# A change to a kernel

A Trainium2 kernel in raw Bass for eight cores. Each change is traced through the code before it is run; then its result is given, and at the end why.

## The inputs

From the reference program:

~~~python
D_MODEL = 2048
BATCH = 2
SEQ = 8192
DEPTH = 1
HEAD_DIM = 128
BLOCK = 128
EPS = 1e-6
DIL_PATTERNS = ((128, 1), (512, 4), (2048, 16))
N_GROUPS = len(DIL_PATTERNS)
A_HEADS_PER_GROUP = 8
A_HEADS = N_GROUPS * A_HEADS_PER_GROUP
A_WIDTH = A_HEADS * HEAD_DIM
A_OUT = A_HEADS_PER_GROUP * HEAD_DIM
B_Q_HEADS = 16
B_KV_HEADS = 2
B_GROUP = B_Q_HEADS // B_KV_HEADS
B_WINDOW = 128
B_Q_WIDTH = B_Q_HEADS * HEAD_DIM
B_KV_WIDTH = B_KV_HEADS * HEAD_DIM
D_FF = 4 * D_MODEL
N_ATTN_HEADS = B_Q_HEADS + A_HEADS
OFF_QA = 0
OFF_KA = OFF_QA + A_WIDTH
OFF_VA = OFF_KA + A_WIDTH
OFF_QB = OFF_VA + A_WIDTH
OFF_KB = OFF_QB + B_Q_WIDTH
OFF_VB = OFF_KB + B_KV_WIDTH
OFF_GA = OFF_VB + B_KV_WIDTH
OFF_GB = OFF_GA + D_MODEL
IN_COLS = OFF_GB + D_MODEL
kernel_name = "hybrid_dilated_swa_sink_gated_block"
def setup_inputs(seed: int = 0) -> dict:
    key = jax.random.key(seed)
    ks = jax.random.split(key, 15)
    f32 = jnp.float32
    def w(k, shape, fan_in):
        return jax.random.normal(k, shape, f32) * (fan_in ** -0.5)
    def gain(k, shape):
        return 1.0 + 0.1 * jax.random.normal(k, shape, f32)
    return {
        "x": jax.random.normal(ks[0], (BATCH, SEQ, D_MODEL), f32),
        "norm1_g": gain(ks[1], (DEPTH, D_MODEL)),
        "w_in": w(ks[2], (DEPTH, D_MODEL, IN_COLS), D_MODEL),
        "q_norm_a": gain(ks[3], (DEPTH, HEAD_DIM)),
        "k_norm_a": gain(ks[4], (DEPTH, HEAD_DIM)),
        "q_norm_b": gain(ks[5], (DEPTH, HEAD_DIM)),
        "k_norm_b": gain(ks[6], (DEPTH, HEAD_DIM)),
        "sinks_b": 0.5 * jax.random.normal(ks[7], (DEPTH, B_Q_HEADS), f32),
        "w_branch_a": w(ks[8], (DEPTH, A_OUT, D_MODEL), A_OUT),
        "w_branch_b": w(ks[9], (DEPTH, B_Q_WIDTH, D_MODEL), B_Q_WIDTH),
        "w_out": w(ks[10], (DEPTH, D_MODEL, D_MODEL), D_MODEL),
        "norm2_g": gain(ks[11], (DEPTH, D_MODEL)),
        "w_ff1": w(ks[12], (DEPTH, D_MODEL, D_FF), D_MODEL),
        "w_ff2": w(ks[13], (DEPTH, D_FF, D_MODEL), D_FF),
    }
~~~

## The kernel

This version passes the check below. Parts that the changes do not touch are left out, as marked.

~~~python
import math
from contextlib import ExitStack
from dataclasses import dataclass
import numpy as np
import ml_dtypes
import concourse.bass as bass
import concourse.mybir as mybir
from concourse.bass_utils import run_bass_kernel_spmd
F32 = mybir.dt.float32
BF16 = mybir.dt.bfloat16
AF = mybir.ActivationFunctionType
ALU = mybir.AluOpType
D = 2048
NCH = 16
TOWN = 2048
TEXT = 4096
DFF = 8192
EPS = 1e-6
NEG = -1.0e9
N_CORES = 8
OFF_QA, OFF_KA, OFF_VA, OFF_QB, OFF_KB, OFF_VB, OFF_GA, OFF_GB = 0, 3072, 6144, 9216, 11264, 11520, 11776, 13824
IN_COLS = 15872
class Grp:
    def __init__(self, name, d, halo, nheads):
        self.name, self.d, self.halo, self.nheads = name, d, halo, nheads
        self.start = TOWN - halo
        self.L = (halo + TOWN) // d
        self.Lq = TOWN // d
        self.nb = self.Lq // 128 + 1
        self.nblk = d * self.nb
        self.ktot = halo + TOWN
# ... lines 32 to 34 left out
GB = Grp("b", 1, 128, 2)
AGRPS = [GA0, GA1, GA2]
def alibi_slopes():
    i = np.arange(1, 41, dtype=np.float32)
    return (2.0 ** (-8.0 * i / 40)).astype(np.float32)
NPIECE = 84
KPIECE = 52
NV = {"a0": 8, "a1": 8, "a2": 8, "b": 2}
STEPS, NG, TAIL, LEAD = 160, 128, 16, 8
def gate_steps():
    weight = [4 if s % 20 in range(4, 12) else 3 for s in range(STEPS)]
    total, done, acc, out = sum(weight), 0, 0, []
    for x in weight:
        acc += x
        want = acc * (NG - TAIL - LEAD) // total
        out.append(want - done)
        done = want
    return out
class Area:
    def __init__(self, nc, base, limit):
        self.nc, self.base, self.limit, self.n = nc, base, limit, 0
    def at(self, name, shape, dtype, off):
        nbytes = int(np.prod(shape[1:])) * (4 if dtype == F32 else 2)
        assert off % 32 == 0 and self.base + off + nbytes <= self.limit, (name, off, nbytes)
        self.n += 1
        return self.nc.alloc_sbuf_tensor_at(f"{name}_{self.n}", list(shape), dtype, offset=self.base + off)
def ap_of(t):
    return t if isinstance(t, bass.AP) else t[:]
def custom_ap(base_ap, extra_off, dims):
    a = ap_of(base_ap)
    return bass.AP(a.tensor, a.offset + extra_off, [list(a.ap[0])] + [list(x) for x in dims])
class Q:
    def __init__(self, eng):
        self.eng, self.seen = eng, {}
    def wait_ge(self, sem, value):
        if self.seen.get(sem.name, 0) < value:
            self.seen[sem.name] = value
            self.eng.wait_ge(sem, value)
# ... lines 73 to 94 left out
    def __init__(self, n, limits):
        self.free, self.usable, self.limits = list(range(n)), set(range(n)), limits
        self.of, self.use, self.next = {}, {}, 0
        self.total = [0] * 16
# ... lines 99 to 112 left out
NOST = 6
class Plan:
    def __init__(self):
# ... lines 116 to 126 left out
        self.gz_stored = [[] for _ in range(32)]
        self.slot_done = {}
        self.slot_last = {}
        self.upto = KPIECE
# ... lines 131 to 133 left out
        self.v_stored = {}
        self.nk = 0
    def add(self, kind, **kw):
        it = Item(kind, **kw)
        self.order.append(it)
        return it
    def load(self, upto=KPIECE):
        for p in self.slots.fill(upto):
            s = self.slots.of[p]
            self.add("wload", i=p, stage=s, n=self.slots.use[p], mm=self.slot_done.get(s, ()))
    def release(self, pieces, mm):
        for p, ev in zip(pieces, mm):
            s = self.slots.of[p]
            self.slot_done[s] = ev
            self.slot_last[s] = len(self.order)
            if s in self.slots.usable:
                self.slots.free.append(s)
        self.load(self.upto)
    def main_bank(self):
        b = self.main % self.ring
        self.main += 1
        return b
    def flush(self):
        while self.pending:
            it = self.pending.pop(0)
            if it.kind == "ep":
                lo, cnt = self.sum_ring
                b = lo + self.nsum % cnt
                self.nsum += 1
                it.sum_bank, it.sum_free = b, self.bank_free[b]
                self.bank_free[b] = ("f_ln", it.n)
            self.order.append(it)
# ... lines 166 to 168 left out
        it = Item("val", n=self.nv, g=g, i=blk, pieces=pieces, ncols=ncols, col0=col0, bank=bank, t0=t0,
                  bank_free=self.bank_free[bank], stage=s, stage_use=self.stage_uses[s])
# ... lines 171 to 180 left out
    def proj(self, piece, t0, n, dst, **kw):
        self.nf += 1
        b = self.main_bank()
        it = Item("proj", n=self.nf, pieces=(piece,), t0=t0, ncols=n, bank=b, bank_free=self.bank_free[b],
                  job=dst, **kw)
        self.order.append(it)
        self.flush()
        self.add("proj2", job=it)
        self.bank_free[b] = ("f_out", self.nf)
        self.pending.append(Item("ep", n=self.nf, job=it))
# ... lines 191 to 195 left out
        it = Item("gate", n=self.ng, i=i // 4, j=i % 4, pieces=(piece,), bank=b, bank_free=self.bank_free[b],
                  stage=s, stage_use=self.z_uses[s])
# ... lines 198 to 208 left out
    def put_out(self, it, idx):
        s = self.no % NOST
        self.no += 1
        it.stage, it.stage_use, it.pieces = s, self.o_uses[s], (idx,)
        self.o_uses[s] += 1
        self.o_stored[idx].append((s, 16 * self.o_uses[s]))
    def add_pv(self, st):
        g, h, _, is_b, slot, _ = UNITS[st // 4]
        it = self.add("pv", i=st // 4, j=st % 4, n=st)
        if is_b:
            self.put_out(it, slot)
        return [(h, c) for c in range(4)] if g is GA2 and st % 4 == 3 else []
    def add_fin(self, h, c):
        self.put_out(self.add("fin", i=h, j=c), h)
    def build(self):
        self.norm_stage()
        self.key_stage()
        self.tail = Tail(self)
        self.attention_stage()
        self.tail.tail_slots(self)
    def norm_stage(self):
        self.load(4)
# ... lines 231 to 233 left out
        def va(sl, j):
            nonlocal vb
            self.values(GA2, j, tuple(4 * sl + i for i in range(4)), 512, 512 * sl, vb % 4)
            vb += 1
        def tr(j):
            for half in range(2):
                b = 4 + (2 * j + half) % 4
                self.add("tr", i=j, j=half, bank=b, bank_free=self.bank_free[b])
                self.bank_free[b] = ("x_tc1", j + 1) if half else ("x_tc0", j + 1)
# ... lines 243 to 257 left out
        for s, ev in ((8, ("x_norm", 32)), (9, ("x_norm", 32)), (10, ("x_tr", 64))):
            self.slot_done[s] = ev
        self.load()
        for j in range(28, 32):
# ... lines 262 to 264 left out
    def halo_head(self, g, h, piece):
        s = self.nk % 2
        self.nk += 1
        for t in range(0, g.halo, 512):
            self.proj(piece, g.start + t, min(512, g.halo), ("k", g, s, t), first=t == 0, stage_use=self.k_uses[s])
        self.k_uses[s] += 1
        self.k_stored[g.name, h] = (s, 16 * self.k_uses[s])
        self.pending.append(Item("kstore", n=self.nf, g=g, i=h, stage=s))
        self.release((piece,), [("f_mm", self.nf)])
# ... lines 274 to 296 left out
                    gk, h = heads.pop(0)
                    self.cols.append(("c", OFF_KA + (1024 if gk is GA1 else 0) + 128 * h, 0))
                    self.halo_head(gk, h, pc)
                    pc += 1
                if nblock % 5 == 3 and ncomb < 12:
                    self.add("tcomb", i=ncomb)
                    ncomb += 1
            self.v_stored[g.name] = list(self.stage_uses)
            self.release(pieces, [("v_mm", self.nv)] * len(pieces))
        self.values_done = ("v_mm", self.nv)
        for gk, h in heads:
            self.halo_head(gk, h, pc)
            self.cols.append(("c", OFF_KB + 128 * h, 0))
            pc += 1
        self.flush()
        self.halo_done = ("f_mm", self.nf)
        for x in range(4):
            self.add("tcomb", i=12 + x)
        assert ncomb == 12 and pc == KPIECE
        self.nf_halo = self.nf
    def attention_stage(self):
        nk = self.tail.nk
        f0 = self.nf_halo
        self.key_banks = list(self.bank_free)
        self.v_total, self.k_total = list(self.stage_uses), list(self.k_uses)
        for q in range(nk):
            self.add("kquad", i=q)
        for u in range(3):
            self.add("qload", i=u)
        for g in (GA0, GA1, GA2, GB):
            self.add("kload", g=g, i=0)
            self.add("vload", g=g, i=0)
        self.add("restore")
        self.add("esx")
        self.ring, self.z_slots = 4, 6
        self.bank_free = [("f_out", f0 + 4 * nk - 4)] * 3 + [("f_out", f0 + 4 * nk)] * 3 + [("f_ln", f0 + 4 * nk)] * 2
        self.attn_free = list(self.bank_free)
        old = self.slots
        self.slots = Slots(7, {})
        self.slots.of, self.slots.use, self.slots.next = old.of, old.use, KPIECE
        self.slots.free = [6, 0, 1, 2, 3, 4, 5]
        self.key_total = list(old.total)
        self.slots.total = [old.total[k] + self.tail.key_uses[k] if k < TSLOT else old.total[k] for k in range(16)]
        for s in range(6):
            self.slot_done[s] = ("prod", self.tail.prod[nk - 1, "P4"])
        self.upto = NPIECE
        self.load(NPIECE)
        def job(i):
            p = KPIECE + i // 4
            self.gate(i, p)
            if i % 4 == 3:
                self.release((p,), [("g_mm", self.ng)])
        per_step = gate_steps()
        ng = 0
        for i in range(LEAD):
            if i in (1, 2):
                self.add("kend", i=i - 1)
            elif i in (3, 4):
                self.add("prep", i=i - 3)
            job(i)
            ng += 1
        fin = []
        for st in range(STEPS):
            u, f = divmod(st, 4)
            self.add("scores", i=u, j=f, n=st)
            if st > 0:
                fin += self.add_pv(st - 1)
            if fin:
                self.add_fin(*fin.pop(0))
            if f == 1 and u >= 1:
                if u + 1 < NU:
                    self.add("prep", i=u + 1)
                g, h, _, is_b, _, bj = UNITS[u - 1]
                if u + 2 < NU:
                    self.add("qload", i=u + 2, n=u)
                if not is_b and h < 7:
                    self.add("kload", g=g, i=h + 1, n=u)
                    self.add("vload", g=g, i=h + 1, n=u)
                elif is_b and bj == 7:
                    self.add("kload", g=GB, i=1, n=u)
                    self.add("vload", g=GB, i=1, n=u)
            for _ in range(per_step[st]):
                job(ng)
                ng += 1
        self.add_pv(STEPS - 1)
        for h, c in fin:
            self.add_fin(h, c)
        self.add("oload")
        for i in range(ng, NG):
            if i == NG - 8:
                self.add("tload")
            if i == NG - 6:
                self.add("ocomb")
            if i == NG - 3:
                self.add("tsum")
            job(i)
        assert self.slots.next == NPIECE
TSLOT = 12
PAIRS = []
for i_ in range(4):
    for g_ in (GA2, GA0, GA1):
        PAIRS.append(("k", g_, (2 * i_, 2 * i_ + 1)))
PAIRS.append(("k", GB, (0, 1)))
for i_ in range(4):
    h_ = 2 * i_
    PAIRS += [("q", GA0, (5 * h_, 5 * h_ + 5)), ("q", GB, (5 * h_ + 3, 5 * h_ + 4)), ("q", GA1, (5 * h_ + 1, 5 * h_ + 6)),
              ("q", GB, (5 * h_ + 8, 5 * h_ + 9)), ("q", GA2, (5 * h_ + 2, 5 * h_ + 7))]
NKQ = 2 * len(PAIRS)
B11, B21, B22, T1, T2, T3, T4 = range(7)
PRODUCT = {"P1": (0, "A11", B11, True), "P2": (0, "A12", B21, False), "P6": (1, "S2", T2, True),
           "P7": (1, "A21", T3, False), "P4": (1, "A22", T4, False), "P5": (2, "S1", T1, True),
           "P3": (2, "S4", B22, False)}
BRANCH = {"a11": (6, "Wa0", 0), "a12": (7, "Wa0", 1), "a21": (6, "Wa1", 0), "a22": (7, "Wa1", 1)}
QUARTER = {"11": (0, 0), "12": (0, 1), "21": (1, 0), "22": (1, 1)}
@dataclass
class Quad:
    i: int
    p: int
    kind: str
    n: int
    s: int
    kd: int
    ke: int
    ku: int
    ka: int
    kc: int
    src: int
class Tail:
    def __init__(self, plan):
        self.quads = [Quad(i, i % 2, "K", i // 2, 0, 0, 0, 0, 0, 0, 0) for i in range(NKQ)]
        self.nk = NKQ
        nd = ne = nu = na = ncb = 0
        for p in range(2):
# ... lines 430 to 439 left out
        self.ws = [4 * (q.i // 2) if q.kind == "K" else 2 * NKQ + 4 * (q.i - NKQ) for q in self.quads]
        self.prod, nprod = {}, 0
        for q in self.quads:
            for i, name in self.products(q):
                if name[0] != "s":
                    nprod += 1
                    self.prod[i, name] = nprod
        self.slot, self.slot_use, self.slot_free = {}, {}, {}
        old = sorted(range(TSLOT // 2), key=lambda s: plan.slot_last[s])
        self.key_uses = self.assign(self.quads[:NKQ], [2 * s + x for s in old for x in range(2)])
        self.key_first = dict(plan.slot_done)
    def tail_slots(self, plan):
        old = sorted(range(TSLOT // 2), key=lambda s: plan.slot_last[s])
        self.assign(self.quads[NKQ:], [2 * s + x for s in old for x in range(2)])
    def assign(self, quads, first):
        freed = []
        for q in quads:
            for i, name in self.products(q):
                at = self.quads[i]
                if name in PRODUCT and (at.kind != "K" or at.p):
                    freed.append((i, PRODUCT[name][1], self.prod[i, name]))
                elif name in ("a12", "a22"):
                    freed.append((i, BRANCH[name][1], self.prod[i, name]))
        uses, n = [0] * TSLOT, 0
        for q in quads:
# ... lines 465 to 482 left out
    def blocks(self, q):
        return ["A21", "A22", "A11", "A12"] + (["Wa0", "Wa1"] if q.kind == "D" else [])
    def products(self, q):
        if q.kind == "K":
            names = [(q.i, "P1")]
            if q.i:
                names += [(q.i - 1, "P4"), (q.i - 1, "s22")]
# ... lines 490 to 492 left out
            return names + ([(q.i, "P4")] if q.i == NKQ - 1 else [])
        names = [(q.i, "P1")]
        if q.i > NKQ and self.quads[q.i - 1].kind != "D":
            names.append((q.i - 1, "P4"))
# ... lines 497 to 501 left out
def area_of(n):
    return (n + 6) % 8
SLOPES = alibi_slopes()
UNITS = []
# ... lines 506 to 510 left out
NU = len(UNITS)
def attn_blocks(g, f):
    if g.d == 1:
        return [(128 * (4 * f + j), 4 * f + j, 4 * f + j + 1, 4 * f + j, 4 * f + j + 1) for j in range(4)]
    if g.d == 4:
        return [(512 * f + 128 * j, 3 + 4 * f + j if j else f, 4 + 4 * f + j, 5 * f + j, 5 * f + j + 1)
                for j in range(4)]
    return [(128 * r, r, 16 + r, r, 16 + r) for r in range(4 * f, 4 * f + 4)]
def count_steps(kind_of):
    seen, out = {}, []
    for st in range(STEPS):
        k = kind_of(st)
        seen[k] = seen.get(k, 0) + 1
        out.append((k, seen[k]))
    return out
def step_kind(st):
    g = UNITS[st // 4][0]
    return "b" if g is GB else "a0" if g is GA0 else "a12"
STEP_N = count_steps(step_kind)
OUT_FREE = {"b": "o_b", "a0": "o_a0", "a12": "o_add"}
SUM_FREE = {"b": "r_ln", "a0": "d_copy", "a12": "d_add"}
def build_program():
    nc = bass.Bass("TRN2", target_bir_lowering=False, dynamic_dma_scratch_size=4096)
    def dram(name, shape, dt, kind):
        return nc.dram_tensor(name, list(shape), dt, kind=kind).ap()
# ... lines 536 to 563 left out
    order = plan.order
    tail = plan.tail
    quads = tail.quads
    psum = [nc.alloc_psum_tensor(f"bank{i}", [128, 512], F32) for i in range(8)]
    CB = 4224
# ... lines 569 to 575 left out
    g2 = carea.at("g2", [128, NCH], F32, 704)
    st = [carea.at(f"st{i}", [128, 4], F32, 768 + 32 * i) for i in range(3)]
    A = Area(nc, CB + 1216, 229344)
    W0, OWN, HAL = 0, 32768, 98304
    RX = HAL + 65536
    VST = RX + 32768
    G1 = VST + 4096
    RTAB = G1 + 8192
# ... lines 584 to 592 left out
    FREE = RTAB + 2560
# ... lines 594 to 601 left out
    KEYB = {"a0": 4352, "a1": 5120, "a2": 8192, "b": 4352}
# ... lines 603 to 611 left out
    PT = [A.at(f"PT{i}", [128, 1024], BF16, off + 16384 + 2048 * i) for i in range(2)]
# ... lines 613 to 615 left out
    PS = [A.at(f"PS{i}", [128, 512], BF16, (W0 + 31744, off + 20480)[i]) for i in range(2)]
# ... lines 617 to 624 left out
    U = A.at("U", [128, 7, 8, 512], BF16, OWN)
# ... lines 626 to 628 left out
    H = A.at("H", [128, 7, 8, 512], BF16, HAL)
    ACC = HAL + 57344
# ... lines 631 to 636 left out
    S = {}
    es = ExitStack()
    def sems(*names):
        for name in names:
            S[name] = es.enter_context(nc.semaphore(name))
# ... lines 642 to 648 left out
    sems("tcomb", "kc")
    sems("e_c", "e_p", "s_mm", "p_exp", "p_t", "p_s", "pv_mm", "ps_mm", "r_ln", "r_rec", "o_b", "o_a0", "d_copy",
         "o_add", "d_add", "n_ln", "n_rec", "o_fin")
    sems("prod", "wsum", "snap", "t16", "t15", "comb", "ocomb")
    sems("sig", "m_ga", "m_c", "m_gb", "m_add")
    sems("acc_t", "acc11", "acc22", "acc12", "acc21", "h2", "sqe", "sqacc", "hl_hi", "hl_lo", "n2_sum", "n2_ln", "n2_exp", "r2")
    sems("uc", "u_relu", "u_act", "u12", "vmul", "rmul")
    def after(e, ev):
        if ev:
            e.wait_ge(S[ev[0]], ev[1])
    def weight(p):
        return w[plan.slots.of[p]]
    def weight_in(e, p):
        e.wait_ge(S[f"w_in{plan.slots.of[p]}"], 16 * plan.slots.use[p])
    def hsl(c, t0, n):
        if t0 < TOWN:
            return hH[:, t0 // 512, c, t0 % 512:t0 % 512 + n]
        return hO[:, c, t0 - TOWN:t0 - TOWN + n]
    def normed(c, j):
        if j < 16:
            return hH[:, j // 4, c:c + 8, 128 * (j % 4):128 * (j % 4) + 128]
        return hO[:, c:c + 8, 128 * j - TOWN:128 * j - TOWN + 128]
    def perm(tile, d, L, u0, n):
        if d == 1:
            return tile[:, u0:u0 + n]
        return custom_ap(tile, u0 // d, [[1, n // d], [L, d]])
    def step_free(st, names, bank):
        if st == 0:
            return plan.attn_free[bank]
        kind, n = STEP_N[st - 1]
        return names[kind], n
    def head_slots(e, idx, stored, sem):
        for s, v in stored[idx]:
            e.wait_ge(S[f"{sem}{s}"], v)
    nquad = len(quads)
    def prod_done(e, i, name):
        e.wait_ge(S["prod"], tail.prod[i, name])
    def slot_ready(e, q, name):
        ev = tail.slot_free[q.i, name]
        k = tail.slot[q.i, name]
        if ev:
            e.wait_ge(S["prod"], ev[0])
            e.wait_ge(S["wsum"], ev[1])
        elif q.kind == "K":
            after(e, tail.key_first[k // 2])
            after(e, tail.key_first[k] if k in tail.key_first else None)
        else:
            after(e, plan.slot_done[k // 2])
            if k in plan.slot_done:
                after(e, plan.slot_done[k])
    def block_in(e, q, name):
        k = tail.slot[q.i, name]
        old = (plan.key_total if q.kind == "K" else plan.slots.total)[k]
        e.wait_ge(S[f"w_in{k}"], 16 * (old + tail.slot_use[q.i, name]))
    def wblock(q, name):
        return tw[tail.slot[q.i, name]]
    def weight_sum(e, eng, q, x):
        name, a, b, op = (("S1", "A21", "A22", ALU.add), ("S2", "S1", "A11", ALU.subtract),
                          ("A21", "A11", "A21", ALU.subtract), ("S4", "A12", "S2", ALU.subtract))[x]
        for src in (a, b):
            if src[0] == "A":
                block_in(e, q, src)
        e.wait_ge(S["wsum"], tail.ws[q.i] + x)
        if name[0] == "S":
            slot_ready(e, q, name)
        eng.tensor_tensor(out=wblock(q, name)[:], in0=wblock(q, a)[:], in1=wblock(q, b)[:], op=op).then_inc(S["wsum"], 1)
    def head_comb(e, eng, p, y):
        x, half = divmod(y, 2)
        if p:
            prod_done(e, quads[NKQ + 80 * p - 9].i, "P4")
        e.wait_ge(S["ocomb"], 8 * p + y)
        if x == 0:
# ... lines 721 to 735 left out
    NKF = F0 + 4 * NKQ
    def keys_done(e):
        prod_done(e, NKQ - 1, "P4")
        e.wait_ge(S["f_out"], NKF)
        for s in range(4):
            e.wait_ge(S[f"h_out{s}"], 16 * ((NKQ // 2 + 1 - s // 2) // 2))
    def operand(q, op, c):
        if q.kind != "K":
            return (U if q.kind in "EY" else H)[:, op, c, :]
        t = 512 * q.p
        if op in (T2, T3, T4):
            return kT[op][:, c, t:t + 512]
        t += 0 if op in (B11, B21) else 1024
        return hO[:, c + (8 if op in (B21, B22) else 0), t:t + 512]
# ... lines 750 to 764 left out
        by = quads[q.src + c]
# ... lines 766 to 773 left out
    def operand_free(e, q):
        if q.kind == "D" and q.p == 0:
            e.wait_ge(S["g_mm"], NG)
        else:
            prod_done(e, quads[q.i - q.n - 1].i, "P4")
    def nsqacc(q, x):
        return 30 * q.p + max(0, 4 * q.n + x + 1 - 2)
    def pe_program(eng):
# ... lines 782 to 799 left out
        def product(q, name):
# ... lines 801 to 803 left out
            else:
                e.wait_ge(S["wsum"], tail.ws[q.i] + {"S1": 1, "S2": 2, "A21": 3, "S4": 4}[wname])
            if first:
                bank_ready(q, r)
# ... lines 808 to 821 left out
            for c in range(8):
                operand_in(e, q, op, c)
                mm = eng.matmul(psum[3 * (q.i % 2) + r][:, :], lhsT=wblock(q, wname)[:, 128 * c:128 * c + 128],
                                rhs=operand(q, op, c), start=first and c == 0, stop=c == 7,
                                skip_group_check=not first)
            mm.then_inc(S["prod"], 1)
        def key_sum(q, x):
            m = 4 * q.i + ("11", "22", "12", "21").index(x)
            e.wait_ge(S["f_sq"], F0 + m + 1)
            if m < 2:
                after(e, plan.key_banks[6 + m])
                e.wait_ge(S["f_ln"], F0)
            else:
                e.wait_ge(S["f_ln"], F0 + m - 1)
            eng.matmul(psum[6 + m % 2][:, :], lhsT=ones[:], rhs=sq[m % 4][:], start=True,
                       stop=True).then_inc(S["f_sum"], 1)
        e.wait_ge(S["ones"], 1)
        for it in order:
# ... lines 840 to 851 left out
            elif k == "val":
                g, nk = it.g, NCH // len(it.pieces)
                if g is GA2:
                    e.wait_ge(S["x_tc0"], it.i + 1)
# ... lines 856 to 866 left out
                for c in range(NCH):
                    if c % nk == 0:
                        weight_in(e, it.pieces[c // nk])
                    wt = weight(it.pieces[c // nk])
                    mm = eng.matmul(psum[it.bank][:, 0:it.ncols], lhsT=lhs[c],
                                    rhs=wt[:, c % nk * it.ncols:(c % nk + 1) * it.ncols], start=c == 0,
                                    stop=c == NCH - 1)
                mm.then_inc(S["v_mm"], 1)
# ... lines 875 to 886 left out
            elif k == "kquad":
                for i, name in tail.products(quads[it.i]):
                    if name[0] == "s":
                        key_sum(quads[i], name[1:])
# ... lines 891 to 914 left out
            elif k == "scores":
# ... lines 916 to 920 left out
                for role in range(2):
# ... lines 922 to 925 left out
                    for j, x in enumerate(ent):
                        kb = x[1 + role]
                        mm = eng.matmul(psum[4 + role][:, 128 * j:128 * j + 128],
                                        lhsT=Kt[g.name][:, 128 * kb:128 * kb + 128], rhs=Qt[u % 3][:, x[0]:x[0] + 128],
                                        start=True, stop=True)
                    mm.then_inc(S["s_mm"], 1)
            elif k == "pv":
                u, f = it.i, it.j
# ... lines 934 to 947 left out
        def branch(q, name):
# ... lines 949 to 959 left out
            for c in range(8):
                mm = eng.matmul(psum[b][:, :], lhsT=wblock(q, wname)[:, 128 * c:128 * c + 128],
                                rhs=oA[q.p][:, t, c, :], start=c == 0, stop=c == 7)
            mm.then_inc(S["prod"], 1)
        for q in quads[NKQ:]:
            for i, name in tail.products(q):
                if name in BRANCH:
                    branch(quads[i], name)
# ... lines 968 to 976 left out
    def act_program(eng):
        e = Q(eng)
        nb_b = 0
        def key_square(q, x):
            m = 4 * q.i + ("11", "22", "12", "21").index(x)
            if x == "11":
                prod_done(e, q.i, "P2")
                src = psum[3 * (q.i % 2)][:, :]
            else:
                e.wait_ge(S["kc"], 3 * q.i + {"22": 1, "12": 2, "21": 3}[x])
                src = {"22": k15, "12": k16[q.i % 2], "21": ks1[q.i % 2]}[x][:]
            e.wait_ge(S["f_sum"], F0 + m - 3 if m >= 4 else F0)
            e.wait_ge(S["x_norm"], 32)
            eng.activation(out=sq[m % 4][:], in_=src, func=AF.Square).then_inc(S["f_sq"], 1)
        def key_factor(q, x):
            m = 4 * q.i + ("11", "22", "12", "21").index(x)
            r = rb[m % 4]
            e.wait_ge(S["f_sum"], F0 + m + 1)
            e.wait_ge(S["f_out"], F0 + m - 3 if m >= 4 else F0)
            eng.activation(out=r[:], in_=psum[6 + m % 2][:, :], func=AF.Ln, bias=128.0 * EPS).then_inc(S["f_ln"], 1)
            e.wait_ge(S["f_ln"], F0 + m + 1)
            eng.activation(out=r[:], in_=r[:], func=AF.Exp, scale=-0.5).then_inc(S["f_rb"], 1)
        def key_quad(q):
            if q.i >= 2:
                e.wait_ge(S["f_out"], F0 + 4 * (q.i - 2) + 4)
            prod_done(e, q.i, "P1")
            e.wait_ge(S["x_norm"], 32)
            eng.copy(out=ks1[q.i % 2][:], in_=psum[3 * (q.i % 2)][:, :]).then_inc(S["snap"], 1)
# ... lines 1005 to 1014 left out
        for it in order:
# ... lines 1016 to 1026 left out
            elif k == "norm":
# ... lines 1028 to 1034 left out
                eng.activation(out=xs[s][:], in_=xt[t][:], func=AF.Square,
                               accum_out=st[t][:, 0:1]).then_inc(S["x_sq"], 1)
                e.wait_ge(S["x_sq"], j + 1)
                eng.activation(out=st[t][:, 1:2], in_=st[t][:, 0:1], func=AF.Ln, scale=1.0 / D,
                               bias=EPS).then_inc(S["x_ln"], 1)
                e.wait_ge(S["x_ln"], j + 1)
                eng.activation(out=st[t][:, 2:3], in_=st[t][:, 1:2], func=AF.Exp,
                               scale=-0.5).then_inc(S["x_rstd"], 1)
            elif k == "tr" and it.j == 0:
# ... lines 1044 to 1096 left out
            elif k == "scores":
                for role in range(2):
                    e.wait_ge(S["s_mm"], 2 * n + role + 1)
                    if n >= 2:
                        e.wait_ge(S["p_t"], 2 * (n - 2) + role + 1)
# ... lines 1102 to 1150 left out
        def sigmoids(kd):
            p, n = divmod(kd, 8)
            e.wait_ge(S[f"gt_in{kd % 2}"], 32 * (kd // 2 + 1))
            for j in range(2):
                g = gt[p][kd % 2][:, j, :, :]
                eng.activation(out=g, in_=g, func=AF.Sigmoid).then_inc(S["sig"], 1)
# ... lines 1157 to 1208 left out
        def norm_factors(p):
            for t in range(2):
                r = r2b[:, 512 * t:512 * t + 512]
                e.wait_ge(S["n2_sum"], 2 * p + t + 1)
                eng.activation(out=r, in_=psum[6 + t][:, :], func=AF.Ln, scale=1.0 / D, bias=EPS).then_inc(S["n2_ln"], 1)
            for t in range(2):
                r = r2b[:, 512 * t:512 * t + 512]
                e.wait_ge(S["n2_ln"], 4 * p + t + 1)
                eng.activation(out=r, in_=r, func=AF.Exp).then_inc(S["n2_exp"], 1)
        def inverse_factors(p):
            e.wait_ge(S["vmul"], 32 * p + 32)
            e.wait_ge(S["n2_exp"], 2 * p + 2)
            eng.activation(out=r2b[:], in_=r2b[:], func=AF.Ln).then_inc(S["n2_ln"], 2)
            e.wait_ge(S["n2_ln"], 4 * p + 4)
            eng.activation(out=r2b[:], in_=r2b[:], func=AF.Exp, scale=-1.0).then_inc(S["r2"], 1)
# ... lines 1224 to 1249 left out
    def gate_stage_free(e, job):
        e.wait_ge(S[f"z_out{job.stage}"], 16 * job.stage_use)
        if job.stage_use == 0 and job.stage < 2:
            for s in (2 * job.stage, 2 * job.stage + 1):
                e.wait_ge(S[f"v_out{s}"], 16 * plan.v_total[s])
        elif job.stage_use == 0:
            e.wait_ge(S["f_sum"], NKF)
            e.wait_ge(S["f_out"], NKF)
    def dve_program(eng):
# ... lines 1259 to 1283 left out
        def key_bank(q, r):
            return psum[3 * (q.i % 2) + r][:, :]
        def key_c21(q):
            prod_done(e, q.i, "P4")
            e.wait_ge(S["snap"], q.i + 1)
            e.wait_ge(S["t15"], q.i + 1)
            eng.tensor_tensor(out=ks1[q.i % 2][:], in0=key_bank(q, 1), in1=ks1[q.i % 2][:],
                              op=ALU.add).then_inc(S["kc"], 1)
# ... lines 1292 to 1317 left out
        def key_quad(q):
# ... lines 1319 to 1324 left out
            e.wait_ge(S["snap"], q.i + 1)
            prod_done(e, q.i, "P6")
            if q.i >= 2:
                e.wait_ge(S["f_out"], F0 + 4 * (q.i - 2) + 3)
            eng.tensor_tensor(out=k16[q.i % 2][:], in0=key_bank(q, 1), in1=ks1[q.i % 2][:],
                              op=ALU.add).then_inc(S["t16"], 1)
            if o:
                key_out(o, "22")
                e.wait_ge(S["f_out"], F0 + 4 * o.i + 2)
            prod_done(e, q.i, "P5")
            eng.tensor_tensor(out=k15[:], in0=key_bank(q, 2), in1=ks1[q.i % 2][:], op=ALU.add).then_inc(S["t15"], 1)
            if o:
                key_out(o, "12")
                key_out(o, "21")
            prod_done(e, q.i, "P7")
            e.wait_ge(S["t15"], q.i + 1)
            eng.tensor_tensor(out=k15[:], in0=key_bank(q, 1), in1=k15[:], op=ALU.add).then_inc(S["kc"], 1)
# ... lines 1342 to 1344 left out
            key_out(q, "11")
            prod_done(e, q.i, "P3")
            e.wait_ge(S["t16"], q.i + 1)
            eng.tensor_tensor(out=k16[q.i % 2][:], in0=key_bank(q, 2), in1=k16[q.i % 2][:],
                              op=ALU.add).then_inc(S["kc"], 1)
        eng.memset(ones[:], 1.0).then_inc(S["ones"], 1)
        for it in order:
# ... lines 1352 to 1364 left out
            elif k == "norm":
                j = it.i
                e.wait_ge(S["x_rstd"], j + 1)
                e.wait_ge(S["c_g1"], 16)
                eng.scalar_tensor_tensor(out=xs[j % 2][:], in0=xt[j % 3][:], scalar=st[j % 3][:, 2:3], in1=g1b[:],
                                         op0=ALU.mult, op1=ALU.mult).then_inc(S["x_norm"], 1)
            elif k == "tr" and it.j == 1:
# ... lines 1372 to 1405 left out
            elif k == "scores":
# ... lines 1407 to 1431 left out
                else:
                    after(e, plan.slot_done[7])
                    keys_done(e)
                eng.tensor_tensor(out=PS[p][:], in0=PT[p][:, 0:512], in1=PT[p][:, 512:1024],
# ... lines 1436 to 1485 left out
        def bank(q, r):
            return psum[3 * (q.i % 2) + r][:, :]
        def kept_sums(q, x):
            e.wait_ge(S["snap"], q.i + 1)
            prod_done(e, q.i, "P6" if x == "t16" else "P5")
            if q.i == NKQ:
                if x == "t16":
# ... lines 1493 to 1539 left out
        def next_sum(q, x):
            if q.i + 1 < nquad:
                weight_sum(e, eng, quads[q.i + 1], x)
        def merge_quad(q):
            p, kd = q.p, q.kd
            g = gt[p][kd % 2]
            def gate(j, x):
                o, t = QUARTER[x]
                return g[:, j, o, 512 * t:512 * t + 512]
            def branch_a(x):
                b, _, _ = BRANCH["a" + x]
                prod_done(e, q.i, "a" + x)
                e.wait_ge(S["sig"], 2 * kd + 2)
                eng.tensor_tensor(out=gate(0, x), in0=psum[b][:, :], in1=gate(0, x), op=ALU.mult).then_inc(S["m_ga"], 1)
            def gate_b(x, src):
                e.wait_ge(S["sig"], 2 * kd + 2)
                eng.tensor_tensor(out=gate(1, x), in0=src, in1=gate(1, x), op=ALU.mult).then_inc(S["m_gb"], 1)
            def merged(x, dst):
                eng.tensor_tensor(out=dst, in0=gate(0, x), in1=gate(1, x), op=ALU.add).then_inc(S["m_add"], 1)
# ... lines 1559 to 1566 left out
            next_sum(q, 0)
            prod_done(e, q.i, "P7")
            e.wait_ge(S["t15"], q.i + 1)
            eng.tensor_tensor(out=t15[:], in0=bank(q, 1), in1=t15[:], op=ALU.add).then_inc(S["m_c"], 1)
# ... lines 1571 to 1573 left out
            next_sum(q, 2)
            prod_done(e, q.i, "P2")
            gate_b("11", bank(q, 0))
            e.wait_ge(S["m_ga"], 4 * kd + 1)
# ... lines 1578 to 1583 left out
            merged("22", U[:, B22, q.n, :])
            prod_done(e, q.i, "P3")
            e.wait_ge(S["t16"], q.i + 1)
            eng.tensor_tensor(out=t16[:], in0=bank(q, 2), in1=t16[:], op=ALU.add).then_inc(S["m_c"], 1)
# ... lines 1588 to 1593 left out
            combine(q, 2)
            prod_done(e, q.i, "P4")
            eng.tensor_tensor(out=s1[q.i % 2][:], in0=bank(q, 1), in1=s1[q.i % 2][:], op=ALU.add).then_inc(S["m_c"], 1)
            e.wait_ge(S["m_c"], 3 * kd + 3)
# ... lines 1598 to 1601 left out
        def acc_of(q, x):
            o, t = QUARTER[x]
            return acc[area_of(q.n)][:, o, 512 * t:512 * t + 512]
        def acc_ready(q):
            if q.kind == "E":
                e.wait_ge(S[f"xr_in{area_of(q.n)}"], 16 * (q.p + 1))
            elif q.s == 0:
                e.wait_ge(S["vmul"], 32 * q.p + 4 * q.n + 4)
            else:
                e.wait_ge(S["acc21"], q.ka - 7)
        def acc_kept(q, x):
            t, done = {"22": (t15, "t15"), "12": (t16, "t16"), "21": (s1[q.i % 2], "t16")}[x]
            acc_ready(q)
            e.wait_ge(S[done], q.i + 1)
            if q.kind == "Y" and q.s:
                e.wait_ge(S["acc" + x], q.ka - 7)
            a = acc_of(q, x)
            eng.tensor_tensor(out=a, in0=a, in1=t[:], op=ALU.add).then_inc(S["acc_t"], 1)
        def acc_sum(q, x):
            name, r, kept = {"11": ("P2", 0, 0), "22": ("P7", 1, 1), "12": ("P3", 2, 2), "21": ("P4", 1, 3)}[x]
            prod_done(e, q.i, name)
            e.wait_ge(S["acc_t"], 3 * q.ka + kept)
            a = acc_of(q, x)
            eng.tensor_tensor(out=a, in0=bank(q, r), in1=a, op=ALU.add).then_inc(S["acc" + x], 1)
        def scale_up(p, m):
            n, x = divmod(m, 4)
            o, t = divmod(x, 2)
            a = acc[area_of(n)][:, o, 512 * t:512 * t + 512]
            e.wait_ge(S["n2_exp"], 2 * p + 2)
            e.wait_ge(S["h2"], 32 * p + 32)
            e.wait_ge(S["sqe"], 32 * p + 32)
            eng.tensor_tensor(out=a, in0=a, in1=r2b[:, 512 * t:512 * t + 512], op=ALU.mult).then_inc(S["vmul"], 1)
        def scale_down(q, x):
            o, t = QUARTER[x]
            a = acc[area_of(q.n)][:, o, 512 * t:512 * t + 512]
            if q.kind != "Y" or q.s < 3:
                return
            e.wait_ge(S["acc" + x], q.ka + 1)
            e.wait_ge(S["r2"], q.p + 1)
            eng.tensor_tensor(out=a, in0=a, in1=r2b[:, 512 * t:512 * t + 512], op=ALU.mult).then_inc(S["rmul"], 1)
        def up21(q):
            prod_done(e, q.i, "P4")
            e.wait_ge(S["snap"], q.i + 1)
            eng.tensor_tensor(out=s1[q.i % 2][:], in0=bank(q, 1), in1=s1[q.i % 2][:], op=ALU.add).then_inc(S["uc"], 1)
        def split_squares(p):
            for t in range(2):
                sq_ = r2b[:, 512 * t:512 * t + 512]
                hi, lo = hl[t]
                e.wait_ge(S["sqacc"], 30 * p + 30)
                prod_done(e, quads[NKQ + 80 * p + 15].i, "P4")
                eng.tensor_copy(out=hi, in_=sq_).then_inc(S["hl_hi"], 1)
                e.wait_ge(S["hl_hi"], 2 * p + t + 1)
                eng.tensor_tensor(out=lo, in0=sq_, in1=hi, op=ALU.subtract).then_inc(S["hl_lo"], 1)
        for q in quads[NKQ:]:
# ... lines 1656 to 1682 left out
            if q.kind == "U":
                prod_done(e, q.i, "P7")
                e.wait_ge(S["t15"], q.i + 1)
                eng.tensor_tensor(out=t15[:], in0=bank(q, 1), in1=t15[:], op=ALU.add).then_inc(S["uc"], 1)
                next_sum(q, 3)
                prod_done(e, q.i, "P3")
                e.wait_ge(S["t16"], q.i + 1)
                eng.tensor_tensor(out=t16[:], in0=bank(q, 2), in1=t16[:], op=ALU.add).then_inc(S["uc"], 1)
# ... lines 1691 to 1723 left out
    def out_stage_free(e, it):
        e.wait_ge(S[f"o_out{it.stage}"], 16 * it.stage_use)
        if it.stage_use == 0:
            e.wait_ge(S["f_out"], NKF)
            after(e, plan.slot_done[7])
    def sp_program(eng):
        e = Q(eng)
        nb_b = nfin = 0
        def xload(j):
            if j >= 3:
                e.wait_ge(S["x_norm"], j - 2)
            eng.dma_start(out=xt[j % 3][:], in_=xe[128 * j:128 * j + 128, :]).then_inc(S[f"x_in{j % 3}"], 16)
        def pair_stored(kind, g, x):
            for n, (kd, gg, heads) in enumerate(PAIRS):
                if kd == kind and gg is g and x in heads:
                    e.wait_ge(S[f"h_out{2 * (n % 2) + heads.index(x)}"], 16 * (n // 2 + 1))
        def store_pair(n):
            kind, g, heads = PAIRS[n]
            for o, x in enumerate(heads):
                e.wait_ge(S["f_out"], F0 + 4 * (2 * n + 1) + 3 + o)
                dst = ks[g.name][x, :, g.halo:g.ktot] if kind == "k" else qs[x]
                eng.dma_start(out=dst, in_=hst[2 * (n % 2) + o][:]).then_inc(S[f"h_out{2 * (n % 2) + o}"], 16)
        eng.dma_start(out=ident[:], in_=ident_in[:, :]).then_inc(S["c_id"], 16)
        for it in order:
# ... lines 1748 to 1756 left out
            elif k == "restore":
                prod_done(e, NKQ - 1, "P5")
                e.wait_ge(S["hx_out"], 16)
                eng.dma_start(out=hO[:, 0:8, 1024:2048], in_=hx[:, :, :]).then_inc(S["hx_in"], 16)
            elif k == "qload":
                u = it.i
                pair_stored("q", UNITS[u][0], u)
                if n:
                    e.wait_ge(S["s_mm"], 8 * n)
                else:
                    for s in range(2):
# ... lines 1768 to 1795 left out
            elif k == "kload":
# ... lines 1797 to 1799 left out
                if n:
                    e.wait_ge(S["s_mm"], 8 * n)
                else:
                    prod_done(e, NKQ - 1, "P4")
                eng.dma_start(out=Kt[it.g.name][:, :], in_=ks[it.g.name][it.i]).then_inc(S["kin_" + it.g.name], 16)
            elif k == "vload":
# ... lines 1806 to 1809 left out
                else:
                    prod_done(e, NKQ - 1, "P4")
                sem = S["vin_" + it.g.name]
                if it.g is GA2:
# ... lines 1814 to 1826 left out
        def heads_in(p):
            for op, g, t in ((B11, 1, 0), (T3, 1, 1), (B22, 2, 1), (B21, 2, 0)):
                k = 4 if op == T3 else 1 + op
                eng.dma_start(out=H[:, op, :, :], in_=oTd[2 * p + t, g]).then_inc(S[f"o_in{k}"], 16)
        def branch_heads_in(p):
            for t in range(2):
                eng.dma_start(out=oA[p][:, t, :, :], in_=oTd[2 * p + t, 0]).then_inc(S["o_in0"], 16)
        def gates_in(kd):
            p, n = divmod(kd, 8)
            for j in range(2):
                eng.dma_start(out=gt[p][kd % 2][:, j, :, :],
                              in_=gz[16 * j + n:16 * j + n + 9:8, :, 1024 * p:1024 * p + 1024].rearrange(
                                  "h p t -> p h t")).then_inc(S[f"gt_in{kd % 2}"], 16)
        def residual_in(p, n):
            eng.dma_start(out=acc[area_of(n)][:, :, :],
                          in_=xT_in[n:n + 9:8, :, 1024 * p:1024 * p + 1024].rearrange("h p t -> p h t")
                          ).then_inc(S[f"xr_in{area_of(n)}"], 16)
        def store(p, n, o, t, count):
            eng.dma_start(out=out[n + 8 * o, :, 1024 * p + 512 * t:1024 * p + 512 * (t + count)],
                          in_=acc[area_of(n)][:, o, 512 * t:512 * (t + count)]).then_inc(S[f"y_out{area_of(n)}"], 16)
        e.wait_ge(S["s_mm"], 2 * STEPS)
        e.wait_ge(S["p_t"], 2 * STEPS)
        e.wait_ge(S["pv_mm"], STEPS)
# ... lines 1850 to 1857 left out
        for p in range(2):
# ... lines 1859 to 1873 left out
            for n in (0, 1) if p else (2, 3):
                prod_done(e, d7.i, "a22")
                residual_in(p, n)
            for n in (2, 3) if p else (4, 5):
# ... lines 1878 to 1886 left out
            else:
                prod_done(e, quads[NKQ + 71].i, "P4")
                heads_in(1)
            for n in range(8):
# ... lines 1891 to 1910 left out
    def out_store(eng, it):
        eng.dma_start(out=oTd[it.j, it.pieces[0] // 8, :, it.pieces[0] % 8, :], in_=ost[it.stage][:]
                      ).then_inc(S[f"o_out{it.stage}"], 16)
    def pool_program(eng):
        e = Q(eng)
        def wload(p, s, freed):
            after(e, freed)
            eng.dma_start(out=w[s][:], in_=w_in[p]).then_inc(S[f"w_in{s}"], 16)
        def block_load(q, name):
            slot_ready(e, q, name)
            if q.kind == "D" and name[0] == "W":
                src = wdc[q.n, 4 + int(name[2])]
            else:
                x = ("A21", "A22", "A11", "A12").index(name)
                src = {"D": wdc, "E": wec, "U": w_ff1, "Y": w_ff2}[q.kind][8 * q.s + q.n, x]
                if q.kind == "Y" and q.s == 3:
                    src = wyc[q.n, x]
            if q.kind in "DE":
                e.wait_ge(S["wcache"], 16 * 56)
            eng.dma_start(out=wblock(q, name)[:], in_=src).then_inc(S[f"w_in{tail.slot[q.i, name]}"], 16)
        def key_block(q, name):
            slot_ready(e, q, name)
            x = ("A21", "A22", "A11", "A12").index(name)
            eng.dma_start(out=wblock(q, name)[:], in_=w_kq[q.n, x]).then_inc(S[f"w_in{tail.slot[q.i, name]}"], 16)
        def cache(i):
            if i < 16:
                dst, src = wdc[i // 2, 2 * (i % 2):2 * (i % 2) + 2], w_bb[i // 2, 2 * (i % 2):2 * (i % 2) + 2]
            elif i < 24:
                dst, src = wdc[i - 16, 4:6], w_ba[i - 16]
            elif i >= 40:
                n, x = divmod(i - 40, 2)
                dst, src = wyc[n, 2 * x:2 * x + 2], w_ff2[24 + n, 2 * x:2 * x + 2]
            else:
                n, x = divmod(i - 24, 2)
                dst, src = wec[n, 2 * x:2 * x + 2], w_out[n, 2 * x:2 * x + 2]
            eng.dma_start(out=dst, in_=src).then_inc(S["wcache"], 16)
        def add_squares(q, x):
            y = ("11", "22", "12", "21").index(x)
            if q.n == 0 and y < 2:
                return
            m = nsqacc(q, y)
            t = QUARTER[x][1]
            dst = r2b[:, 512 * t:512 * t + 512]
            e.wait_ge(S["sqe"], 4 * q.ke + y + 1)
            e.wait_ge(S["sqacc"], m - 1)
            eng.tensor_tensor(out=dst, in0=dst, in1=rt[m % 2][:], op=ALU.add).then_inc(S["sqacc"], 1)
        for it in order:
            if it.kind == "wload":
                if it.i == 4:
                    e.wait_ge(S["x_in2"], 16)
                wload(it.i, it.stage, it.mm)
            elif it.kind == "kquad":
                q = quads[it.i]
                if it.i == 0:
                    for name in tail.blocks(q):
                        key_block(q, name)
                if it.i % 2 == 0 and it.i + 2 < NKQ:
                    for name in tail.blocks(q):
                        key_block(quads[it.i + 2], name)
                if it.i >= NKQ - 56:
                    prod_done(e, it.i, "P1")
                    cache(it.i - NKQ + 56)
            elif it.kind == "tload":
                for name in tail.blocks(quads[NKQ]):
                    block_load(quads[NKQ], name)
            elif it.kind == "gate2":
                job = it.job
                e.wait_ge(S["g_dve" if job.stage % 2 else "g_act"], job.evict_n)
                eng.dma_start(out=gz[job.i, :, 512 * job.j:512 * job.j + 512], in_=zst[job.stage][:]
                              ).then_inc(S[f"z_out{job.stage}"], 16)
        for name in tail.blocks(quads[NKQ + 1]):
            block_load(quads[NKQ + 1], name)
        for q in quads[NKQ:]:
            prev = quads[q.i - 1]
            if q.i and prev.kind == "E":
                add_squares(prev, "12")
                add_squares(prev, "21")
            for name in tail.blocks(quads[q.i + 2]) if q.i + 2 < nquad else []:
                block_load(quads[q.i + 2], name)
            if q.kind == "E":
                for x in ("11", "22"):
                    add_squares(q, x)
    with nc.Block() as block:
        @block.sync
        def _(e):
            sp_program(e)
        @block.gpsimd
        def _(e):
            pool_program(e)
        @block.scalar
        def _(e):
            act_program(e)
        @block.vector
        def _(e):
            dve_program(e)
        @block.tensor
        def _(e):
            pe_program(e)
    return nc
def piece_columns():
    plan = Plan()
    plan.build()
    return plan.cols + [("c", OFF_GA + 128 * i, 0) for i in range(32)]
def pair_columns():
    out = []
    for kind, g, heads in PAIRS:
        if kind == "k":
            out.append([(OFF_KB if g is GB else OFF_KA + 1024 * AGRPS.index(g)) + 128 * h for h in heads])
        else:
            out.append([OFF_QB + 128 * UNITS[u][5] if g is GB else OFF_QA + 1024 * UNITS[u][5] + 128 * UNITS[u][1]
                        for u in heads])
    return out
def tile_w_kq(w):
    out = np.empty((NKQ // 2, 4, 128, 1024), np.float32)
    for n, cols in enumerate(pair_columns()):
        for x, (o, k) in enumerate(((1, 0), (1, 1), (0, 0), (0, 1))):
            out[n, x] = w[1024 * k:1024 * k + 1024, cols[o]:cols[o] + 128].reshape(8, 128, 128).transpose(
                1, 0, 2).reshape(128, 1024)
    return out
def tile_w_in(w):
    out = np.empty((NPIECE, 128, 2048), np.float32)
    for i, (kind, c0, c) in enumerate(piece_columns()):
        if kind == "c":
            out[i] = w[:, c0:c0 + 128].reshape(16, 128, 128).transpose(1, 0, 2).reshape(128, 2048)
        else:
            nk, ncol = (4, 512) if kind == "v" else (8, 256)
            out[i] = w[128 * nk * c:128 * nk * (c + 1), c0:c0 + ncol].reshape(nk, 128, ncol).transpose(
                1, 0, 2).reshape(128, 2048)
    return out
def quad_blocks(w, nq):
    t = w.reshape(2, 8, 128, 2, nq, 128).transpose(4, 3, 0, 2, 1, 5).reshape(nq, 2, 2, 128, 1024)
    return np.ascontiguousarray(np.stack([t[:, 1, 0], t[:, 1, 1], t[:, 0, 0], t[:, 0, 1]], axis=1))
def make_rtab(has_prev):
    kk = np.arange(128)[:, None].astype(np.float64)
    qq = np.arange(128)[None, :].astype(np.float64)
    cur = np.where(qq >= kk, -(qq - kk), NEG)
    prev_a = np.where(qq <= kk, -(128 + qq - kk), NEG)
    prev_b = np.where(qq < kk, -(128 + qq - kk), NEG)
    neg = np.full((128, 128), NEG)
    ha = prev_a if has_prev else neg
    hb = prev_b if has_prev else neg
    return np.ascontiguousarray(np.stack([cur, prev_a, prev_b, ha, hb], axis=1).astype(np.float32))
# ... lines 2053 to 2082 left out
_CACHE = {}
def kernel(**inputs):
    if "nc" not in _CACHE:
        _CACHE["nc"] = build_program()
    nc = _CACHE["nc"]
    maps = make_in_maps(**inputs)
    res = run_bass_kernel_spmd(nc, maps, core_ids=list(range(N_CORES)))
    outp = np.zeros((2, 4 * TOWN, D), np.float32)
    for c in range(N_CORES):
        b, s = divmod(c, 4)
        outp[b, s * TOWN:(s + 1) * TOWN] = res.results[c]["out"].reshape(D, TOWN).T
    return outp
~~~

## The check

Each version is built for the chip and then run in the instruction-level simulator with its race detector on. The run must end, and the outputs must be finite and agree with the reference within bounds. A version can fail by a data race, a semaphore race, a deadlock, NaN or inf, wrong values, a read of memory that it has not written, or a refusal by the build. The simulator fills memory that was never written with NaN and refuses most reads of bytes that still belong to an earlier tile.

## Change 1, to the kernel above

~~~diff
--- before.py
+++ after.py
@@ -378,6 +378,8 @@
             for _ in range(per_step[st]):
                 job(ng)
                 ng += 1
+            if st % 5 < 2 and st < 140:
+                self.add("cache", i=2 * (st // 5) + st % 5, n=st)
         self.add_pv(STEPS - 1)
         for h, c in fin:
             self.add_fin(h, c)
@@ -1967,9 +1969,9 @@
                 if it.i % 2 == 0 and it.i + 2 < NKQ:
                     for name in tail.blocks(q):
                         key_block(quads[it.i + 2], name)
-                if it.i >= NKQ - 56:
-                    prod_done(e, it.i, "P1")
-                    cache(it.i - NKQ + 56)
+            elif it.kind == "cache":
+                e.wait_ge(S["s_mm"], 2 * it.n + 2)
+                cache(it.i)
             elif it.kind == "tload":
                 for name in tail.blocks(quads[NKQ]):
                     block_load(quads[NKQ], name)
~~~

### Trace

1. Hunks in order.
 - Hunk 1: attention_stage appends a "cache" item after a step's gate jobs when `st % 5 < 2 and st < 140`, with i = `2 * (st // 5) + st % 5` and n = st.
 - Hunk 2: pool_program loses, inside "kquad", `if it.i >= NKQ - 56`, `prod_done(e, it.i, "P1")` and `cache(...)`. A new branch waits `s_mm` ≥ `2 * it.n + 2` and calls `cache(it.i)`. Touched: wdc, wec, wyc (DRAM), `wcache`, `prod`, `s_mm`.

2. Indices. st=0 gives i=0, st=1 gives 1, st=5 gives 2, st=70 gives 28, st=135 gives 54 and st=136 gives 55. That is 28 × 2 = 56 calls, each i once. `wcache` still totals 16*56 = 896, the value block_load awaits.

3. Do consumers still follow? "tload" is added at job NG-8, after step 159, and `block_load(quads[NKQ])` waits 896 before reading wdc. Y blocks with s == 3 read wyc later on the same Pool program, behind that wait. The copies are DRAM to DRAM from Pool's queue, which is legal. This closes.

4. Can the new wait hang? At st=0 Pool awaits s_mm ≥ 2; PE issues two increments per "scores" item, so step st brings 2*st+2. The scores item stands before the cache item in `order`, as do the wloads and gate2 stores of earlier jobs. Pool therefore holds back only later work, and PE's scores need only earlier items in the printed order. The last wait is 2*136+2 = 274 of 320. The left-out waits in scores are not seen; the printed order shows no cycle.

5. What else did the removed wait order? NKQ = 2*33 = 66, so the last removed wait was P1 of quad 65, after which Pool went on to the attention wloads. Now Pool reaches them right after issuing key blocks; the last are issued at it.i=62 for quad 64.

6. First wloads: `self.slots.free = [6, 0, 1, 2, 3, 4, 5]`, so piece 52 appears to go to slot 6 (fill is left out). slot_done is overwritten by P4 of quad 65 only for `range(6)`. Slot 6 keeps an event of the earlier key stage, so its wload issues without any wait on the quads.

7. Is slot 6's memory in conflict? The twelve tw slots pair up as `k // 2`, covering w slots 0 to 5. Slot 6's bytes lie outside, so no data race appears there.

8. Is its semaphore shared? wload increments `w_in6`; key_block increments `w_in{tail.slot[...]}`, and tw slot 6 (inside w slot 3) uses the same `w_in6`. The total for k < TSLOT adds `key_uses[k]`, confirming one count. slot_ready also waits `key_first[k]`, guarding the same sharing on entry to the key stage. On exit slot 6 had only the P1 wait.

9. Could a key load on w_in6 be outstanding? A pair uses four loads and three sums, seven of twelve slots. Pair 32's loads at it.i=62 must take slots freed by pair 30, whose products end near quad 61, while pair 31's loads are still live. If assign recycles in freed order, Pool then knows nothing of quads 62 to 65, and eight tw slots hold loads of pairs 31 and 32 not yet known landed. assign is left out, so whether tw slot 6 is among them is not settled.

10. If it is, block_in on PE or DVE awaits 16*(old+use) on w_in6 while the key block and piece 52 can both be in flight. The Trainium skill's DMA page says engine completions of two DMAs sharing a semaphore can fill the count before the first has landed, and that one queue does not order DMAs. The old P1(65) wait excluded this: P6 of quad 64 needs S2, which needs S1, and so A21, A22 and A11 had landed; the others are consumed by quad 64 too.

11. Remaining wloads, slots 0 to 5, wait P4(65), which closes their bytes and w_in0 to w_in5. w_in7 to w_in11 get no attention wload.

12. Weighing: the cache moves themselves hold, by `wcache` 896. The lost ordering before slot 6's wload is the fault found, and it probably meets an outstanding key load on `w_in6`. The forecast is a semaphore race, with a pass if tw slot 6's last load belongs to an older pair.

Verdict before the run: it fails with a semaphore race (chance of passing: 27 in 100).

### Result

The version failed with a semaphore race.

~~~text
SemaphoreRace: Pool (I-1746) increments semaphore 115:w_in6 from 240 to 256 and is not ordered after DVE (I-12496)'s wait for it >= 240, which can be met by Pool (I-1730) (incremented it to 240) and also by this update: on hardware the wait may pass after either.
~~~

## Trying a fix

Steps 8 to 10 found it: Pool I-1746, likely piece 52, raises `w_in6` 240 to 256 unordered after DVE I-12496's wait for 240, which Pool I-1730, likely a key block, meets. Pool needs the last P1 wait back after the last kquad, before any attention wload.

~~~diff
--- before.py
+++ after.py
@@ -1970,4 +1970,6 @@
                     for name in tail.blocks(q):
                         key_block(quads[it.i + 2], name)
+                if it.i == NKQ - 1:
+                    prod_done(e, it.i, "P1")
             elif it.kind == "cache":
                 e.wait_ge(S["s_mm"], 2 * it.n + 2)
~~~

P1 of quad 65 follows the products of quad 64, whose weight sums come after DVE's waits on that pair's blocks, so piece 52's increment of `w_in6` is ordered again. No count changes, and the kernel before the change held the same last wait, so no cycle is added. The 55 earlier P1 waits stay out; `slot_ready` should cover their key loads. The remaining risk is a fault of the moved copies that this race hid. Chance of passing: 90 in 100.

The patched version passed the check.

The pass confirms that one P1 wait is enough, and it cures the fault; the patched version was not run on a chip. "follows the products of quad 64" is too wide: `products` puts P4 of quad 64 after P1 of quad 65, though P4 reads no weight sum. Piece 52 and the key block rested on left-out `fill` and `assign`. Given up is slot 6's load overlapping quads before that P1.

## Why change 1 failed

The rule is in the message and on the Trainium skill's DMA page: two DMAs in flight on one semaphore can satisfy a wait before the first has landed. Before the change, `prod_done(e, it.i, "P1")` at the last "kquad" item protected the load of slot 6, the one free slot outside the `range(6)` that receives the P4 event. A chip could subtract or add a partly stale weight block; not run.

The trace in hindsight. Steps 6, 8 and 10 decided it. The result settles step 9's doubt: a key load in tail slot 6 was indeed exposed to the next increment; that step rested on the left-out `assign`. Its "three sums" should read three slots for sums: `weight_sum` makes four sums, and the one into A21 is in place, so seven slots stands.

Step 10's account of the old P1 wait leaves the order of the products unshown. "the others are consumed by quad 64 too" covers A12, which P2 and S4 read, but it needs P2 or P3 of quad 64 before P1 of quad 65, as the rest needs P6, and part of `products` is left out. The patched version passed with only that last wait put back, which agrees with the account without printing the order.

To carry over. When a wait is moved or removed from a DMA queue, check every later load on that queue whose semaphore is shared with an earlier load, where some wait asks for the earlier load's count without the later one's: something before it on the queue, such as its own event or a wait still standing, must order it after the waits on the earlier load, or after that load's full increment.
